# A change to a kernel

A Trainium2 kernel in raw Bass. Each change is traced through the code before it is run; then its result is given, and at the end why.

## The inputs

From the reference program:

~~~python
D_MODEL = 1024
BATCH = 1
SEQ = 256
DEPTH = 1
DEC_BATCH = 8
DEC_SEQ = 1
PAST_LEN = 2048
PAGE_SIZE = 128
N_META = 16
RET_HEADS = 4
RET_DK = 128
RET_DV = 256
RET_QK = RET_HEADS * RET_DK
RET_V = RET_HEADS * RET_DV
CHUNK = 128
LEAD_PAD = (-N_META) % CHUNK
ROPE_BASE = 10000.0
POOL_WINDOWS = (2, 4, 8, 16)
POOL_GROUPS = 4
POOL_GROUP_DIM = D_MODEL // 8
POOL_WIDTH = POOL_GROUPS * POOL_GROUP_DIM
POOL_BUF = max(POOL_WINDOWS) - 1
N_EXPERTS = 32
TOP_K = 4
D_FF = D_MODEL
SWIGLU_LIMIT = 7.0
SWIGLU_ALPHA = 1.702
MOE_BLOCK = 128
EPS = 1e-6
IN_WIDTHS = (RET_QK, RET_QK, RET_V, RET_V, POOL_WIDTH, D_MODEL, D_MODEL)
IN_TOTAL = sum(IN_WIDTHS)
IN_SPLITS = tuple(int(s) for s in np.cumsum(IN_WIDTHS)[:-1])
kernel_name = "gated_retention_pool_moe_step"
_drawn_inputs = setup_inputs
def setup_inputs(seed: int = 0) -> dict:
    key = jax.random.key(seed)
    ks = jax.random.split(key, 24)
    f32 = jnp.float32
    nrm = lambda k, shape, s: jax.random.normal(k, shape, f32) * s
    return {
        "x_prompt": nrm(ks[0], (BATCH, SEQ, D_MODEL), 1.0),
        "x_sample": nrm(ks[1], (DEC_BATCH, DEC_SEQ, D_MODEL), 1.0),
        "state_ret": nrm(ks[2], (DEPTH, DEC_BATCH, RET_HEADS, RET_DK, RET_DV), 0.5),
        "state_pool": nrm(ks[3], (DEPTH, DEC_BATCH, POOL_BUF, POOL_WIDTH), 1.0),
        "meta_tokens": nrm(ks[4], (N_META, D_MODEL), 1.0),
        "norm_mix": 1.0 + nrm(ks[5], (DEPTH, D_MODEL), 0.05),
        "w_in": nrm(ks[6], (DEPTH, D_MODEL, IN_TOTAL), D_MODEL ** -0.5),
        "ret_gn": 1.0 + nrm(ks[7], (DEPTH, RET_V), 0.05),
        "pool_w": nrm(ks[8], (DEPTH, POOL_GROUPS, POOL_GROUP_DIM, POOL_GROUP_DIM), POOL_GROUP_DIM ** -0.5),
        "pool_scale": 1.0 + nrm(ks[9], (DEPTH, POOL_WIDTH), 0.05),
        "w_ret_branch": nrm(ks[10], (DEPTH, RET_V, D_MODEL), RET_V ** -0.5),
        "w_pool_branch": nrm(ks[11], (DEPTH, POOL_WIDTH, D_MODEL), POOL_WIDTH ** -0.5),
        "w_out": nrm(ks[12], (DEPTH, D_MODEL, D_MODEL), D_MODEL ** -0.5),
        "norm_ffn": 1.0 + nrm(ks[13], (DEPTH, D_MODEL), 0.05),
        "w_router": nrm(ks[14], (DEPTH, D_MODEL, N_EXPERTS), D_MODEL ** -0.5),
        "b_router": nrm(ks[15], (DEPTH, N_EXPERTS), 0.01),
        "w_gate_up": nrm(ks[16], (DEPTH, N_EXPERTS, D_MODEL, 2 * D_FF), D_MODEL ** -0.5),
        "b_gate_up": nrm(ks[17], (DEPTH, N_EXPERTS, 2 * D_FF), 0.02),
        "w_down": nrm(ks[18], (DEPTH, N_EXPERTS, D_FF, D_MODEL), D_FF ** -0.5),
        "b_down": nrm(ks[19], (DEPTH, N_EXPERTS, D_MODEL), 0.02),
        "norm_final": 1.0 + nrm(ks[20], (D_MODEL,), 0.05),
    }
def setup_inputs(seed=0):
    import zlib
    import numpy as np
    out = dict(_drawn_inputs(seed))
    spreads = {}
    factors = {'b_gate_up': 5.648, 'b_down': 6.54}
    for name, (base, spread) in spreads.items():
        noise = np.random.default_rng([zlib.crc32(name.encode()), seed]).standard_normal(out[name].shape)
        drawn = base * np.exp(spread * noise) if base else spread * noise
        out[name] = __import__('jax').numpy.asarray(drawn.astype(out[name].dtype))
    for name, factor in factors.items():
        out[name] = (out[name] * factor).astype(out[name].dtype)
    return out
~~~

## The kernel

This version passes the check below. Parts that the changes do not touch are left out, as marked.

~~~python
from contextlib import ExitStack
import numpy as np
import concourse.bass as bass
from concourse import mybir
F32 = mybir.dt.float32
F32R = mybir.dt.float32r
I32 = mybir.dt.int32
U32 = mybir.dt.uint32
ALU = mybir.AluOpType
ACT = mybir.ActivationFunctionType
AX = mybir.AxisListType
P = 128
D = 1024
KD = D // P
NPR, NS, NM = 256, 8, 16
NT = NPR + NS
NA = NT + NM
H, DK, DV = 4, 128, 256
# ... lines 19 to 21 left out
NE = 32
TOPK = 4
CAP = 64
NPASS = -(-NT // CAP)
# ... lines 26 to 45 left out
T_POOL, T_YB, T_YA, T_OUT, T_END = 44, 48, 56, 64, 72
AUX_BANKS = {}
AUX_AFTER = {n: [] for n in range(-1, T_END)}
def _aux(after, name, banks):
    AUX_BANKS[name] = banks
    AUX_AFTER[after].append(name)
for _j in range(8):
# ... lines 53 to 58 stand in the diff
_aux(18, ("score", 1), (5,))
_aux(19, ("s_next", 0), (6, 7))
_aux(20, ("o", 0), (6, 7))
_aux(21, ("s_next", 1), (4, 5))
_aux(22, ("o", 1), (6, 7))
# ... lines 64 to 72 left out
    last = 0
# ... lines 74 to 77 left out
CHUNKS = ([("in", n) for n in range(0, N_IN, 2)] + [("pb", c) for c in range(2)]
# ... lines 79 to 82 left out
def last_tile(i):
    kind, c = CHUNKS[i]
    return {"in": c + 1, "pb": T_YB + 4 * c + 3, "ret": T_YA + 2 * c + 1, "out": T_OUT + 2 * c + 1}[kind]
# ... lines 86 to 97 stand in the diff
        o, w = CONST[name]
        c[:, o:o + w] = v
    i = np.arange(P, dtype=np.float32)
    put("ident", np.eye(P))
    put("before", np.triu(np.ones((P, P)), 1))
# ... lines 103 to 118 left out
    meta, of_row = np.zeros((P, 1), np.float32), np.zeros((P, NS), np.float32)
# ... lines 120 to 130 left out
def build(nc, ins, outs):
    x_prompt, x_sample, state_ret, state_pool, meta = (
        ins[n] for n in ("x_prompt", "x_sample", "state_ret", "state_pool", "meta_tokens"))
    y_prompt, y_sample, ret_prompt, pool_prompt, ret_sample, pool_sample = outs
    with ExitStack() as ctx:
        def sem(name):
            return ctx.enter_context(nc.semaphore(name))
# ... lines 138 to 140 left out
        def msb(name, n):
            return sb(name, n, F32, mixer_only)
# ... lines 143 to 161 left out
        consts = sb("consts", N_CONST)
        def const(name):
            o, w = CONST[name]
            return consts[:, o:o + w]
        ident, ones = const("ident"), const("ones")
        z_T = sb("z_T", KD * NT).rearrange("p (k t) -> p k t", k=KD)
        y_T = z_T
        normed = sb("normed", 3 * D).rearrange("p (t d) -> p t d", t=3)
        params = sb("params", 28 + 16 * NE)
        norm_mix, gn_w, pool_scale, norm_ffn = (params[:, a:b] for a, b in ((0, 8), (8, 16), (16, 20), (20, 28)))
        b_gu = params[:, 28:28 + 16 * NE].rearrange("p (e m) -> p e m", e=NE)
        small = sb("small", 128)
        stats = small[:, 0:24].rearrange("p (h s) -> p h s", h=H)
        moments = small[:, 24:32].rearrange("p (h s) -> p h s", h=H)
        spread = small[:, 32:36]
        sumsq, rms, rstd = small[:, 40:44], small[:, 44:47], small[:, 48:51]
# ... lines 178 to 181 left out
        beyond = small[0:1, 96:104]
        passes_f = small[0:1, 104:105]
        top_i = sb("top_i", 24, U32).rearrange("p (t j) -> p t j", t=3)
        top_f = sb("top_f", 24).rearrange("p (t j) -> p t j", t=3)
        passes_i = sb("passes_i", 4, I32)
# ... lines 187 to 193 stand in the diff
        q_T = qk[:, 0:H * NT].rearrange("p (h t) -> p h t", h=H)
# ... lines 195 to 200 stand in the diff
        v_few, k_few, k_meta = small_rows[:, 0:DV], small_rows[:, DV:DV + DK], small_rows[:, DV + DK:]
        o_s = normed[:, 2, 0:DV]
# ... lines 203 to 209 stand in the diff
        ret_s = rs.rearrange("p (s h v) -> p s h v", s=2, h=H)
        sc = msb("sc", 2 * H * P)
        scores = sc.rearrange("p (c h i) -> p c h i", c=2, h=H)
        qd_all = msb("qd", 2 * H * P)
# ... lines 214 to 218 left out
        squares = qk[:, D:2 * D]
# ... lines 220 to 231 left out
        g_T = sb("g_T", NT)
        g_b = sb("g_b", NT)
        out_sq = sb("out_sq", D)
        psum = ctx.enter_context(nc.psum_tensor("psum", [P, 8, 512], F32))
        def banks(a, n=1):
# ... lines 237 to 253 stand in the diff
            sem(n) for n in ("pooled_ready", "k_only_ready", "k_meta_ready", "few_cleared"))
        outer_read, o_s_ready, ret_out = sem("outer_read"), sem("o_s_ready"), sem("ret_out")
        spread_ready, spread_rooted = sem("spread_ready"), sem("spread_rooted")
        zeroed = sem("zeroed")
        h_turned, xn_ready = sem("h_turned"), sem("xn_ready")
        logits_done, neg_ready, exp_ready, chosen_ready, placed, passes_ready, place_ready = (
            sem(n) for n in ("logits_done", "neg_ready", "exp_ready", "chosen_ready", "placed", "passes_ready",
                             "place_ready"))
        dve_step, act_step, pool_step = sem("dve_step"), sem("act_step"), sem("pool_step")
        used, half_done = sem("used"), sem("half_done")
        one_hot_ready, pair_hot_ready, gated_ready, gathered, x_ready = (
            sem(n) for n in ("one_hot_ready", "pair_hot_ready", "gated_ready", "gathered", "x_ready"))
        raw_ready, hidden_turned, hidden_took, silu_ready, act_ready = (
            sem(n) for n in ("raw_ready", "hidden_turned", "hidden_took", "silu_ready", "act_ready"))
        gate_biased, gate_clipped, up_clipped = sem("gate_biased"), sem("gate_clipped"), sem("up_clipped")
        down_half, out_ready, gates_turned, g_T_ready, g_b_ready, scattered, y_added = (
            sem(n) for n in ("down_half", "out_ready", "gates_turned", "g_T_ready", "g_b_ready", "scattered", "y_added"))
        gated_turned = sem("gated_turned")
        bias_in = sem("bias_in")
        ffn_in, b_gu_in, gates_ready = (sem(n) for n in ("ffn_in", "b_gu_in", "gates_ready"))
        y_turned, y_sq, y_rms, y_rstd, y_ready = (
            sem(n) for n in ("y_turned", "y_sq", "y_rms", "y_rstd", "y_ready"))
        class Steps:
            def __init__(self, eng, s):
                self.eng, self.s, self.n, self.base = eng, s, 0, 0
            def __call__(self, ins):
                self.n += 1
                ins.then_inc(self.s, 1)
                return ins
            def wait(self):
                self.eng.wait_ge(self.s, self.n + self.base)
# ... lines 285 to 294 stand in the diff
        def chunk_slot(p, c):
            return (c if p is None else len(HEAD) + c) % RING
        def chunk_lap(r, p, c):
# ... lines 298 to 304 left out
        def load_chunk(sp, chunks, p, c):
# ... lines 306 to 308 left out
            if part == "gu":
                src = gu_w[bass.ds(e, 1), :, k, :].rearrange("a p f -> p (a f)")
                sp.dma_start(slot(s), src).then_inc(expert_in[s], 16)
            else:
                src = dn_w[bass.ds(e - 2, 1), :, 2 * k:2 * k + 2, :].rearrange("a p k f -> p (a k) f")
                sp.dma_start(slot(s).rearrange("p (k f) -> p k f", k=2), src).then_inc(expert_in[s], 16)
        block = ctx.enter_context(nc.Block())
        @block.sync
        def _(sp):
            w_in = ins["w_in"].rearrange("l (k p) n -> p (l k) n", p=P)
# ... lines 319 to 329 stand in the diff
                if i >= MIX_SLOTS:
                    sp.wait_ge(tile_done, last_tile(i - MIX_SLOTS) + 1)
                dst = slot(8 + s)
                if kind == "in":
# ... lines 334 to 336 left out
                elif kind == "pb":
                    src = w_pb[:, :, c * 512:c * 512 + 512]
                    dst = dst.rearrange("p (k n) -> p k n", k=PG)
                else:
# ... lines 341 to 349 stand in the diff
            for s in range(4):
                sp.wait_ge(state_out[s], 32)
            sp.wait_ge(stored, 16 * 3)
            for s in range(4, 8):
                load_chunk(sp, HEAD, None, s)
            for i in range(C_PB, len(CHUNKS)):
                mix_chunk(i)
            for s in range(MIX_SLOTS):
                sp.wait_ge(tile_done, last_tile(len(CHUNKS) - MIX_SLOTS + s) + 1)
                load_chunk(sp, HEAD, None, 8 + s)
            def stream(r, chunks, p, first=0):
                for c in range(first, len(chunks)):
                    sp.wait_ge(used, chunk_number(r, p, c) - RING + 1)
# ... lines 363 to 367 left out
            sp.wait_ge(passes_ready, 1)
            passes = sp.value_load(passes_i[0:1, 0:1], min_val=1, max_val=NPASS)
# ... lines 370 to 375 left out
            for t, (c0, n) in enumerate(TILES):
                sp.wait_ge(y_ready, t + 1)
                dst = y_sample.rearrange("b s d -> (b s) d") if t == 2 else y_prompt[0, c0:c0 + n, :]
                sp.dma_start(dst, normed[0:n, t, :]).then_inc(y_out, 16)
            sp.wait_ge(y_out, 16 * 3)
            sp.wait_ge(stored, 16 * 3)
            sp.wait_ge(ret_out, 16)
            for s in range(4):
                sp.wait_ge(state_out[s], 32)
# ... lines 385 to 396 stand in the diff
            pool.dma_start(hist[0:NS * PBUF, :], state_pool.rearrange("l b t c -> (l b t) c")).then_inc(hist_in, 16)
            for b in range(4):
                pool.dma_start(state_s[:, b], state_ret[0, b].rearrange("h d v -> d h v")).then_inc(state_in[b], 16)
            pool.dma_start(pool_w, ins["pool_w"].rearrange("l g c e -> c (l g) e")).then_inc(misc_in, 16)
            pool.dma_start(w_router, ins["w_router"].rearrange("l (k p) e -> p (l k) e", p=P)).then_inc(misc_in, 16)
            pool.dma_start(b_router[:, :], ins["b_router"].broadcast_to([P, NE])).then_inc(misc_in, 16)
            pool.dma_start(pool_sample[0, :, 0:PBUF - 1, :], state_pool[0, :, 1:PBUF, :]).then_inc(stored, 16)
            def only_k(b):
                if b >= 2:
                    pool.wait_ge(aux_done, AUX_AT[("outer", b - 2)] + 1)
                nc.gpsimd.tensor_scalar(k_only[:, b % 2], k_few, const("of_row")[:, b:b + 1], None,
                                        ALU.mult).then_inc(k_only_ready, 1)
            pool.wait_ge(consts_in, 16)
            pool.wait_ge(aux_took, AUX_AT[("k", 3)] + 1)
            nc.gpsimd.tensor_scalar(k_meta, k_few, const("meta_dec"), None, ALU.mult).then_inc(k_meta_ready, 1)
# ... lines 412 to 414 left out
            for g, w in enumerate(WINDOWS):
                pool.wait_ge(act_took, P0 + g + 1)
                src, lag = p_ext[:, g], 1
                for i in range(g + 1):
# ... lines 419 to 421 left out
                    step.wait()
# ... lines 423 to 426 left out
                step.wait()
# ... lines 428 to 448 left out
            pool.dma_start(pool_sample[0, :, PBUF - 1, :], p_rows[32:32 + NS, :]).then_inc(stored, 16)
            nc.gpsimd.memset(route[:, :, :, :], 0.0).then_inc(zeroed, 1)
            nc.gpsimd.memset(top_f[:, :, :], float(NE)).then_inc(zeroed, 1)
            pool.wait_ge(chosen_ready, 1)
            pool.wait_ge(xn_ready, 4)
            pool.dma_start(b_dn[0:NE, :], ins["b_down"].rearrange("l e d -> (l e) d")).then_inc(bias_in, 16)
            pool.dma_start(w_final[:, :], ins["norm_final"].rearrange("(a d) -> a d", a=1).broadcast_to([P, D])).then_inc(
                final_in, 16)
        @block.tensor
        def _(pe):
            mm = pe.matmul
            def aux(a):
# ... lines 461 to 463 left out
                kind, bank = a[0], AUX_BANKS[a][0]
                if kind == "v":
                    j = a[1]
                    pe.wait_ge(act_took, V0 + j + 1)
# ... lines 468 to 471 left out
                elif kind == "k":
                    j = a[1]
                    pe.wait_ge(roped, j + 1)
                    src = k_T[:, j]
# ... lines 476 to 481 stand in the diff
                    for g in range(PG):
                        last = pe.transpose(banks(bank)[:, g * P:g * P + n], hist[0:n, g * P:(g + 1) * P],
                                            ident[0:n, 0:n])
                elif kind == "s_meta":
# ... lines 486 to 500 left out
                elif kind == "o":
                    c = a[1]
                    before = ("s_meta",) if c == 0 else ("s_next", 0)
                    pe.wait_ge(aux_took, max(AUX_AT[("score", c)], AUX_AT[before]) + 1)
# ... lines 505 to 508 left out
                elif kind == "ptok":
                    pe.wait_ge(act_took, P0 + PG)
# ... lines 511 to 520 left out
                elif kind == "z_s":
                    pe.wait_ge(o_s_ready, 1)
                    for v in range(2):
                        last = pe.transpose(banks(bank)[:, v * P:(v + 1) * P], o_s[:, v * P:(v + 1) * P], ident)
                elif kind == "z":
                    j = a[1]
                    for t in range(2):
# ... lines 528 to 557 stand in the diff
                o = psum[:, n % 3]
                if n < N_IN:
                    i, width = n // 2, (NA if n < G0 else NT)
                    w = slot(8 + i % MIX_SLOTS).rearrange("p (k n) -> p k n", k=KD)
                    cols = (n % 2) * P
                    x, nk = u_T, KD
                elif n < T_YB:
                    width, nk = NT, 1
                    if n == T_POOL:
                        pe.wait_ge(misc_in, 3 * 16)
                    g = n - T_POOL
                    pe.wait_ge(pooled_ready, g + 1)
                    mm(o[:, 0:NT], pool_w[:, g], pooled[:, g], start=True, stop=True).then_inc(tile_done, 1)
                    continue
                elif n < T_YA:
# ... lines 573 to 575 left out
                    if d == 0:
                        pe.wait_ge(act_took, T_YB)
                else:
# ... lines 579 to 581 left out
                    x = z_T if n < T_OUT else gate_a
                    w = slot(8 + i % MIX_SLOTS).rearrange("p (k n) -> p k n", k=KD)
                    if n == T_YA:
                        pe.wait_ge(aux_took, AUX_AT[("z", 7)] + 1)
# ... lines 586 to 597 stand in the diff
                if 25 <= n < 25 + NS:
                    read_state(n - 25)
            for t, (c0, n) in enumerate(TILES):
# ... lines 601 to 612 stand in the diff
                              start=k == 0, stop=k == KD - 1)
            last.then_inc(logits_done, 1)
            pe.wait_ge(chosen_ready, 1)
            before = const("before")
# ... lines 617 to 688 left out
            def one_pass(r):
# ... lines 690 to 707 left out
                with pe.Fori(1, NPAIR) as p:
# ... lines 709 to 723 left out
                    for c in range(2 * KD, 3 * KD):
                        use_gate_up(r, p, c, 1)
                        if c == 2 * KD + 2:
                            pe.wait_ge(out_ready, 2 * NPAIR * r + 2 * p)
                            pe.wait_ge(hidden_took, NE * r + 2 * p + 1)
# ... lines 729 to 732 left out
                pe.wait_ge(act_ready, NE * r + NE)
# ... lines 734 to 740 left out
                pe.wait_ge(hidden_took, NE * r + NE)
# ... lines 742 to 744 left out
            passes = pe.value_load(passes_i[0:1, 0:1], min_val=1, max_val=NPASS)
# ... lines 746 to 748 left out
            pe.wait_ge(y_added, ADDS * passes + 1)
            for t, (c0, n) in enumerate(TILES):
                for d in range(KD):
                    last = pe.transpose(banks(2 * t, 2)[0:n, d * P:(d + 1) * P], y_T[:, d, c0:c0 + n], ident)
                last.then_inc(y_turned, 1)
        @block.scalar
# ... lines 755 to 774 stand in the diff
                if n < K0:
                    if n >= 2:
                        act_e.wait_ge(aux_done, AUX_AT[("v", n - 2)] + 1)
                    last = nc.scalar.copy(v_T[:, n % 2], ps[:, 0:NA])
                elif n < P0:
                    j = n - K0
                    if j >= 2:
                        act_e.wait_ge(roped, j - 1)
# ... lines 783 to 792 left out
                elif n < GB0:
                    if n == GA0:
                        act_e.wait_ge(aux_took, AUX_AT[("o", 1)] + 1)
                    last = A(gate_a[:, n - GA0], ps[:, 0:NT], ACT.Sigmoid)
                elif n < N_IN:
                    if n == GB0:
                        act_e.wait_ge(aux_done, AUX_AT[("outer", NS - 1)] + 1)
                    last = A(gate_b[:, n - GB0], ps[:, 0:NT], ACT.Sigmoid)
                else:
                    g = n - T_POOL
                    last = A(pooled[:, g], ps[:, 0:NT], ACT.Copy, scale=pool_scale[:, g:g + 1])
                last.then_inc(act_took, 1)
                if n in ROOT_AFTER:
# ... lines 806 to 831 stand in the diff
            for t, (_, n) in enumerate(TILES):
                A(expd[0:n, t], logits[0:n, t], ACT.Exp, bias=neg_top[0:n, t:t + 1]).then_inc(exp_ready, 1)
            A(sumsq[0:1, 0:1], sumsq[0:1, 0:1], ACT.Silu)
            def take_x(r, g):
                for half in range(2):
                    act_e.wait_ge(gathered, 2 * GATHERS * r + 2 * g + 1 + half)
                    nc.scalar.copy(x_T[:, 4 * half:4 * half + 4].rearrange("p k j c -> p (k j c)"),
                                   psum[:, half]).then_inc(x_ready, 1)
            def take_hidden(r, p, j, last):
                act_e.wait_ge(half_done, NE * r + 2 * p + j + 1)
                nc.scalar.copy(h_raw[:, j, 0:512], psum[:, 2 * j]).then_inc(raw_ready, 1)
                act_e.wait_ge(used, last + 1)
                nc.scalar.copy(h_raw[:, j, 512:D], psum[:, 2 * j + 1]).then_inc(raw_ready, 1)
            def silu(r, p, j):
                act_e.wait_ge(gate_clipped, NE * r + 2 * p + j + 1)
                A(hs[:, :, :], hg[:, :, :], ACT.Silu, scale=ALPHA).then_inc(silu_ready, 1)
            def take_gates(r, p):
                act_e.wait_ge(gated_turned, NPAIR * r + p + 1)
                nc.scalar.copy(g_T[:, :], psum[:, 2, 0:NT]).then_inc(g_T_ready, 1)
            def take_down(r, p, last):
                act_e.wait_ge(down_half, NPAIR * r + p + 1)
                nc.scalar.copy(out_sb[:, 0:512], psum[:, 4]).then_inc(out_ready, 1)
                act_e.wait_ge(used, last + 1)
                nc.scalar.copy(out_sb[:, 512:D], psum[:, 5]).then_inc(out_ready, 1)
            def one_pass(r):
                take_x(r, 0)
                act_e.wait_ge(gates_turned, r + 1)
                nc.scalar.copy(g_b[0:NE, :], psum[0:NE, 3, 0:NT]).then_inc(g_b_ready, 1)
# ... lines 860 to 875 left out
            act_e.wait_ge(passes_ready, 1)
            passes = act_e.value_load(passes_i[0:1, 0:1], min_val=1, max_val=NPASS)
            with act_e.Fori(1, NPASS) as r:
                with act_e.If(passes > r):
                    one_pass(r)
            for t, (_, n) in enumerate(TILES):
                act_e.wait_ge(y_turned, t + 1)
# ... lines 883 to 889 stand in the diff
            V = nc.vector
            step = Steps(dve, dve_step)
            def aux(a):
                i = AUX_AT[a]
                dve.wait_ge(aux_done, i + 1)
                kind, bank = a[0], AUX_BANKS[a][0]
                ps = banks(bank)
# ... lines 897 to 902 left out
                elif kind == "k":
                    j = a[1]
                    c = slice(j * P, (j + 1) * P)
                    V.tensor_scalar(k_tok[:, :, c], ps[:, 0:2 * P].rearrange("p (t c) -> p t c", t=2),
                                    const("k_dec")[:, j:j + 1], None, ALU.mult)
# ... lines 908 to 913 stand in the diff
                        last = V.tensor_reduce(hist_sum[:, g], rows_g[:, :, PBUF - w + 1:], AX.X, ALU.add)
                elif kind == "s_meta":
                    last = V.tensor_copy(ret_s[:, 0], psum[:, bank:bank + H, 0:DV])
                elif kind == "score":
# ... lines 918 to 937 left out
                elif kind == "z_s":
                    dve.wait_ge(act_took, GA0)
# ... lines 940 to 942 left out
                    step.wait()
# ... lines 944 to 950 left out
            def group_norm(i, ps, heads):
                for h in range(heads):
                    step(V.bn_stats(stats[:, h], ps[:, h * DV:(h + 1) * DV]))
                step.wait()
# ... lines 955 to 958 left out
                step(V.reciprocal(spread[:, 0:heads], spread[:, 0:heads]))
                step.wait()
                for h in range(heads):
# ... lines 962 to 981 stand in the diff
                    step(V.scalar_tensor_tensor(y, y, s, const("sin"), ALU.mult, ALU.mult))
                    step.wait()
                    if j < H:
                        V.tensor_tensor(k_T[:, j], x, y, ALU.add).then_inc(roped, 1)
                    else:
# ... lines 987 to 991 left out
                        V.tensor_tensor(q_T[:, h], x[:, 0:NT], y[:, 0:NT], ALU.add).then_inc(roped, 1)
                        if h == H - 1:
                            dve.wait_ge(roped, 8)
                elif T_YB <= n < T_YA:
                    d = n - T_YB
                    dve.wait_ge(tile_done, n + 1)
                    dve.wait_ge(act_took, N_IN)
                    V.tensor_tensor(gate_b[:, d], psum[:, n % 3, 0:NT], gate_b[:, d], ALU.mult).then_inc(dve_took, 1)
                elif T_YA <= n:
                    d = n - T_YA
                    dve.wait_ge(tile_done, n + 1)
                    if d == 0:
                        dve.wait_ge(dve_took, T_YA - T_YB)
                    step(V.tensor_tensor(gate_a[:, d], psum[:, n % 3, 0:NT], gate_a[:, d], ALU.mult))
                    step.wait()
                    V.tensor_tensor(gate_a[:, d], gate_a[:, d], gate_b[:, d], ALU.add).then_inc(dve_took, 1)
                for a in AUX_AFTER[n]:
                    aux(a)
                if n == 33:
# ... lines 1011 to 1020 stand in the diff
            dve.wait_ge(logits_done, 1)
            dve.wait_ge(zeroed, 3)
            for t, (_, n) in enumerate(TILES):
                step(V.scalar_tensor_tensor(logits[0:n, t], psum[0:n, 1, t * NE:(t + 1) * NE], rstd[0:n, t:t + 1],
                                            b_router[0:n, :], ALU.mult, ALU.add))
            step.wait()
            for t, (_, n) in enumerate(TILES):
                step(V.max(top[0:n, t], logits[0:n, t]))
            step.wait()
# ... lines 1030 to 1034 left out
            step.wait()
            for t, (_, n) in enumerate(TILES):
                step(V.tensor_copy(top_f[0:n, t], top_i[0:n, t]))
            step.wait()
# ... lines 1039 to 1043 left out
            step.wait()
# ... lines 1045 to 1064 left out
            iota = const("iota").rearrange("p (t j c) -> p t j c", t=1, j=1).broadcast_to([P, 3, 2, CAP])
# ... lines 1066 to 1087 left out
            step(V.tensor_scalar(beyond, const("passes")[0:1], most, None, ALU.is_lt))
# ... lines 1089 to 1092 left out
            def bias(e, m0):
# ... lines 1094 to 1144 left out
            passes = dve.value_load(passes_i[0:1, 0:1], min_val=1, max_val=NPASS)
# ... lines 1146 to 1164 left out
def kernel(**inputs):
# ... lines 1166 to 1171 left out
    ins = {n[3:]: nc.dram_tensor(n, a.shape, F32, kind="ExternalInput").ap() for n, a in arrays.items()}
# ... lines 1173 to 1176 left out
~~~

## The check

Each version is built for the chip and then run in the instruction-level simulator with its race detector on. The run must end, and the outputs must be finite and agree with the reference within bounds. A version can fail by a data race, a semaphore race, a deadlock, NaN or inf, wrong values, a read of memory that it has not written, or a refusal by the build. The simulator fills memory that was never written with NaN and refuses most reads of bytes that still belong to an earlier tile.

## Change 1, to the kernel above

~~~diff
--- before.py
+++ after.py
@@ -53,6 +53,7 @@
     _aux(_j + 1, ("v", _j), (4 + _j % 2,))
 for _j in range(4):
     _aux(_j + 10, ("k", _j), (4 + _j % 2,))
+_aux(4, ("b_gu",), (7,))
 _aux(9, ("hist",), (6,))
 _aux(15, ("s_meta",), (4, 5, 6, 7))
 _aux(17, ("score", 0), (4,))
@@ -86,12 +87,13 @@
 ROOT_AFTER = {21: 0, 23: 1, 34: 2}
 CONST = {}
 _o = 0
-for _n, _w in (("ident", 128), ("before", 128), ("ones", 128), ("twin", CAP), ("iota", CAP), ("experts", NE), ("passes", 8),
+for _n, _w in (("ident", 128), ("eps", 4), ("before", 128), ("ones", 128), ("twin", CAP), ("iota", CAP), ("experts", NE), ("passes", 8),
                ("cos", NA), ("sin", NA), ("mask", H * P), ("q_dec", H * P), ("k_dec", H), ("meta_dec", 1),
-               ("of_row", NS), ("eps", 1)):
+               ("of_row", NS)):
     CONST[_n] = (_o, _w)
     _o += _w
 N_CONST = _o + (-_o) % 4
+EARLY = CONST["before"][0]
 def constants():
     c = np.zeros((P, N_CONST), np.float32)
     def put(name, v):
@@ -187,7 +189,7 @@
         route = sb("route", 5 * 3 * NE).rearrange("p (a t e) -> p a t e", a=5, t=3)
         logits, expd, chosen, gates, gates_s = (route[:, a] for a in range(5))
         place = sb("place", 3 * (NE + 2)).rearrange("p (t e) -> p t e", t=3)
-        tok = msb("tok", 3 * D).rearrange("p (t d) -> p t d", t=3)
+        x_kept = msb("x_kept", KD * NT).rearrange("p (k t) -> p k t", k=KD)
         u_T = msb("u_T", KD * NA).rearrange("p (k t) -> p k t", k=KD)
         xn_T = u_T[:, :, 0:NT]
         qk = msb("qk", H * NT + H * NA)
@@ -195,6 +197,7 @@
         k_T = qk[:, H * NT:].rearrange("p (h t) -> p h t", h=H)
         gate_a = qk[:, 0:KD * NT].rearrange("p (k t) -> p k t", k=KD)
         vk = msb("vk", 2 * D + 2 * H * DK + DV + 2 * DK)
+        tok = vk[:, 0:3 * D].rearrange("p (t d) -> p t d", t=3)
         v_tok = vk[:, 0:2 * D].rearrange("p (t v) -> p t v", t=2)
         k_tok = vk[:, 2 * D:2 * D + 2 * H * DK].rearrange("p (t d) -> p t d", t=2)
         small_rows = vk[:, 2 * D + 2 * H * DK:]
@@ -203,7 +206,9 @@
         gate_b = vk[:, 0:KD * NT].rearrange("p (k t) -> p k t", k=KD)
         p_ext_all = msb("p_ext", PG * (NM + NPR))
         p_ext = p_ext_all.rearrange("p (g t) -> p g t", g=PG)
-        win = msb("win", 2 * (NM + NPR)).rearrange("p (s t) -> p s t", s=2)
+        win_all = msb("win", 2 * (NM + NPR))
+        win = win_all.rearrange("p (s t) -> p s t", s=2)
+        rstd_row = win_all[:, 0:NA]
         pooled = msb("pooled", PG * NT).rearrange("p (g t) -> p g t", g=PG)
         rs = msb("rs", 2 * H * DV)
         rows = rs[:, 0:D]
@@ -237,17 +242,18 @@
             return psum[:, a:a + n].rearrange("p b c -> p (b c)")
         def h_tok(t):
             return banks((4, 6)[t], 2)
-        consts_in, x_in, rows_in, hist_in, misc_in, final_in = (
-            sem(n) for n in ("consts_in", "x_in", "rows_in", "hist_in", "misc_in", "final_in"))
+        x_in = [sem(f"x_in{t}") for t in range(3)]
+        ident_in, consts_in, rows_in, hist_in, misc_in, final_in = (
+            sem(n) for n in ("ident_in", "consts_in", "rows_in", "hist_in", "misc_in", "final_in"))
         wmix_in = [sem(f"wmix_in{s}") for s in range(MIX_SLOTS)]
         state_in = [sem(f"state_in{s}") for s in range(4)]
         state_out = [sem(f"state_out{s}") for s in range(4)]
         expert_in = [sem(f"expert_in{s}") for s in range(RING)]
         stored, y_out = sem("stored"), sem("y_out")
-        cleared, x_scaled, sq_done, rms_done = (
-            sem(n) for n in ("cleared", "x_scaled", "sq_done", "rms_done"))
-        params_turned, params_ready, x_turned, u_ready = (
-            sem(n) for n in ("params_turned", "params_ready", "x_turned", "u_ready"))
+        cleared, sq_done, rms_done, rstd_ready, rstd_turned, rstd_row_ready = (
+            sem(n) for n in ("cleared", "sq_done", "rms_done", "rstd_ready", "rstd_turned", "rstd_row_ready"))
+        params_turned, params_ready, x_turned, u_ready, kept = (
+            sem(n) for n in ("params_turned", "params_ready", "x_turned", "u_ready", "kept"))
         tile_done, act_took, dve_took = sem("tile_done"), sem("act_took"), sem("dve_took")
         aux_done, aux_took, roped = sem("aux_done"), sem("aux_took"), sem("roped")
         pooled_ready, k_only_ready, k_meta_ready, few_cleared = (
@@ -285,10 +291,8 @@
         def wait_taken(eng, n):
             if n < T_YB:
                 eng.wait_ge(act_took, n + 1)
-            elif n < T_OUT:
+            else:
                 eng.wait_ge(dve_took, n - T_YB + 1)
-            else:
-                eng.wait_ge(act_took, T_YB + n - T_OUT + 1)
         TILES = ((0, P), (P, P), (2 * P, NS))
         gu_w = ins["w_gate_up"].rearrange("l e (k p) f -> (l e) p k f", p=P)
         dn_w = ins["w_down"].rearrange("l e (k p) f -> (l e) p k f", p=P)
@@ -319,11 +323,11 @@
             w_pb = ins["w_pool_branch"].rearrange("l (k p) n -> p (l k) n", p=P)
             w_ret = ins["w_ret_branch"].rearrange("l (k p) n -> p (l k) n", p=P)
             w_out = ins["w_out"].rearrange("l (k p) n -> p (l k) n", p=P)
-            sp.dma_start(tok[:, 0:2, :], x_prompt[0].rearrange("(t p) d -> p t d", p=P)).then_inc(x_in, 16)
-            sp.dma_start(consts[:, :], ins["consts"]).then_inc(consts_in, 16)
-            sp.wait_ge(cleared, 1)
-            sp.dma_start(tok[0:NS, 2, :], x_sample.rearrange("b s d -> (b s) d")).then_inc(x_in, 16)
-            sp.dma_start(tok[32:32 + NM, 2, :], meta).then_inc(x_in, 16)
+            for t in range(2):
+                sp.dma_start(tok[:, t, :], x_prompt[0, t * P:(t + 1) * P, :]).then_inc(x_in[t], 16)
+            sp.wait_ge(cleared, 2)
+            sp.dma_start(tok[0:NS, 2, :], x_sample.rearrange("b s d -> (b s) d")).then_inc(x_in[2], 16)
+            sp.dma_start(tok[NS:NS + NM, 2, :], meta).then_inc(x_in[2], 16)
             def mix_chunk(i):
                 kind, c = CHUNKS[i]
                 s = i % MIX_SLOTS
@@ -341,9 +345,10 @@
                     src = (w_ret if kind == "ret" else w_out)[:, :, c * 256:c * 256 + 256]
                     dst = dst.rearrange("p (k n) -> p k n", k=KD)
                 sp.dma_start(dst, src).then_inc(wmix_in[s], 16)
-            sp.wait_ge(rows_in, 4 * 16)
             for i in range(C_PB):
                 mix_chunk(i)
+                if i == 1:
+                    sp.dma_start(consts[:, EARLY:], ins["consts"][:, EARLY:]).then_inc(consts_in, 16)
                 if MIX_SLOTS + 2 <= i < MIX_SLOTS + 6:
                     load_chunk(sp, HEAD, None, i - MIX_SLOTS - 2)
             sp.wait_ge(o_s_ready, 1)
@@ -385,12 +390,11 @@
         @block.gpsimd
         def _(pool):
             step = Steps(pool, pool_step)
-            nc.gpsimd.memset(tok[0:64, 2, :], 0.0).then_inc(cleared, 1)
+            nc.gpsimd.memset(small[:, 0:4], 1.0).then_inc(cleared, 1)
+            nc.gpsimd.memset(tok[:, 2, :], 0.0).then_inc(cleared, 1)
             nc.gpsimd.memset(place[:, :, :], FAR).then_inc(zeroed, 1)
             nc.gpsimd.memset(k_few[:, :], 0.0).then_inc(few_cleared, 1)
             nc.gpsimd.memset(q_only[:, :, :, :], 0.0).then_inc(few_cleared, 1)
-            for o, name, n in ((0, "norm_mix", 8), (8, "ret_gn", 8), (16, "pool_scale", 4), (20, "norm_ffn", 8)):
-                pool.dma_start(rows[o:o + n, 0:P], ins[name].rearrange("l (a p) -> (l a) p", p=P)).then_inc(rows_in, 16)
             bg = ins["b_gate_up"].rearrange("l e (m p) -> (l e m) p", p=P)
             pool.dma_start(rows[:, P:5 * P].rearrange("r (c p) -> r c p", c=4),
                            bg.rearrange("(c r) p -> r c p", r=P)).then_inc(b_gu_in, 16)
@@ -476,6 +480,10 @@
                     pe.transpose(banks(bank)[:, 0:P], src[:, 0:P], ident)
                     pe.transpose(banks(bank)[:, P:2 * P], src[:, P:2 * P], ident)
                     last = pe.transpose(banks(bank)[0:NS + NM, 2 * P:3 * P], src[:, NPR:NA], ident)
+                elif kind == "b_gu":
+                    pe.wait_ge(b_gu_in, 16)
+                    for c in range(4):
+                        last = pe.transpose(banks(bank)[:, c * P:(c + 1) * P], rows[:, (1 + c) * P:(2 + c) * P], ident)
                 elif kind == "hist":
                     pe.wait_ge(hist_in, 16)
                     n = NS * PBUF
@@ -528,30 +536,26 @@
                         last = pe.transpose(banks(bank)[:, t * P:(t + 1) * P], normed[:, t, j * P:(j + 1) * P], ident)
                 last.then_inc(aux_done, 1)
             def read_state(b):
-                if b == 0:
-                    pe.wait_ge(params_ready, 2)
                 pe.wait_ge(aux_took, AUX_AT[("outer", b)] + 1)
                 for h in range(H):
                     last = mm(psum[32 * h:32 * h + 32, 3, 0:DV], q_only[:, h, b], state_s[:, b % 4, h], start=b == 0,
                               stop=b == NS - 1)
                 last.then_inc(outer_read, 1)
-            pe.wait_ge(consts_in, 16)
+            pe.wait_ge(ident_in, 16)
             pe.wait_ge(rows_in, 4 * 16)
-            pe.transpose(psum[:, 0, 0:28], rows[0:28, 0:P], ident[0:28, 0:28]).then_inc(params_turned, 1)
-            for k in range(KD):
-                if k == 0:
-                    pe.wait_ge(x_scaled, 3)
-                if k >= 4:
-                    pe.wait_ge(u_ready, 2 * (k - 3))
-                for t, n in enumerate((P, P, 48)):
-                    last = pe.transpose(psum[:, 4 + k % 4, t * P:t * P + n], normed[0:n, t, k * P:(k + 1) * P],
-                                        ident[0:n, 0:n])
-                last.then_inc(x_turned, 1)
-            pe.wait_ge(b_gu_in, 16)
-            for c in range(4):
-                last = pe.transpose(psum[:, 3, c * P:(c + 1) * P], rows[:, (1 + c) * P:(2 + c) * P], ident)
-            last.then_inc(params_turned, 1)
-            pe.wait_ge(u_ready, 2 * KD)
+            pe.transpose(psum[:, 7, 384:412], rows[0:28, 0:P], ident[0:28, 0:28]).then_inc(params_turned, 1)
+            for t in range(3):
+                pe.wait_ge(x_in[t], 32 if t == 2 else 16)
+                for k in range(KD):
+                    if t == 0 and k == KD - 1:
+                        pe.wait_ge(params_ready, 1)
+                    last = pe.transpose(psum[:, k, t * P:(t + 1) * P], tok[:, t, k * P:(k + 1) * P], ident)
+                    if t == 2:
+                        last.then_inc(x_turned, 1)
+            pe.wait_ge(rstd_ready, 1)
+            for t, n in enumerate((P, P, NS + NM)):
+                mm(psum[:, 5 + t, 384:384 + n], rstd[:, t:t + 1].broadcast_to([P, P]), ident[:, 0:n], start=True,
+                   stop=True).then_inc(rstd_turned, 1)
             for n in range(T_END):
                 if n >= 3:
                     wait_taken(pe, n - 3)
@@ -586,12 +590,14 @@
                     if n == T_OUT:
                         pe.wait_ge(dve_took, T_OUT - T_YB)
                 pe.wait_ge(wmix_in[i % MIX_SLOTS], 16 * (i // MIX_SLOTS + 1))
+                if n == 0:
+                    pe.wait_ge(kept, 1)
+                if n == 1:
+                    pe.wait_ge(kept, KD)
                 for k in range(nk):
+                    if n == 0:
+                        pe.wait_ge(u_ready, k + 1)
                     last = mm(o[:, 0:width], w[:, k, cols:cols + P], x[:, k, 0:width], start=k == 0, stop=k == nk - 1)
-                    if n >= T_OUT and k == 0:
-                        for t, (c0, m) in enumerate(TILES):
-                            mm(o[:, c0:c0 + m], tok[0:m, t, d * P:(d + 1) * P], ident[0:m, 0:m], start=False,
-                               stop=False)
                 last.then_inc(tile_done, 1)
                 for a in AUX_AFTER[n]:
                     aux(a)
@@ -601,12 +607,13 @@
                 bank = (4, 6, 3)[t]
                 if t == 0:
                     wait_taken(pe, T_END - 1)
+                    pe.wait_ge(consts_in, 16)
                 for d in range(KD):
                     o = banks(bank, 2)[0:n, d * P:(d + 1) * P] if t < 2 else psum[0:n, 3 if d < 4 else 0,
                                                                                  (d % 4) * P:(d % 4 + 1) * P]
                     last = pe.transpose(o, y_T[:, d, c0:c0 + n], ident)
                 last.then_inc(h_turned, 1)
-            pe.wait_ge(dve_took, T_END - T_YB)
+            pe.wait_ge(act_took, T_YB + T_END - T_OUT)
             for t, (c0, n) in enumerate(TILES):
                 for k in range(KD):
                     last = mm(psum[0:n, 1, t * NE:(t + 1) * NE], xn_T[:, k, c0:c0 + n], w_router[:, k],
@@ -755,20 +762,22 @@
         def _(act_e):
             step = Steps(act_e, act_step)
             A = nc.scalar.activation
-            act_e.wait_ge(x_in, 48)
-            for t, n in enumerate((P, P, 48)):
-                step(A(squares[0:n], tok[0:n, t], ACT.Square, accum_out=sumsq[0:n, t:t + 1]))
-                step.wait()
-            act_e.wait_ge(consts_in, 16)
-            for t, n in enumerate((P, P, 48)):
-                A(rms[0:n, t:t + 1], sumsq[0:n, t:t + 1], ACT.Sqrt, bias=const("eps")[0:n], scale=1.0 / D).then_inc(
-                    rms_done, 1)
-            act_e.wait_ge(params_ready, 1)
+            act_e.dma_start(consts[:, 0:EARLY], ins["consts"][:, 0:EARLY]).then_inc(ident_in, 16)
+            for o, name, n in ((0, "norm_mix", 8), (8, "ret_gn", 8), (16, "pool_scale", 4), (20, "norm_ffn", 8)):
+                act_e.dma_start(rows[o:o + n, 0:P], ins[name].rearrange("l (a p) -> (l a) p", p=P)).then_inc(rows_in, 16)
+            act_e.wait_ge(cleared, 1)
+            step(A(small[:, 1:2], small[:, 0:1], ACT.Sqrt))
+            for t in range(3):
+                act_e.wait_ge(x_in[t], 32 if t == 2 else 16)
+                A(squares, tok[:, t], ACT.Square, accum_out=sumsq[:, t:t + 1]).then_inc(sq_done, 1)
+                act_e.wait_ge(sq_done, t + 1)
+            act_e.wait_ge(ident_in, 16)
+            A(rms, sumsq[:, 0:3], ACT.Sqrt, bias=const("eps")[:, 0:1], scale=1.0 / D).then_inc(rms_done, 1)
             for k in range(KD):
                 act_e.wait_ge(x_turned, k + 1)
-                A(u_T[:, k, 0:NT], psum[:, 4 + k % 4, 0:NT], ACT.Copy, scale=norm_mix[:, k:k + 1]).then_inc(u_ready, 1)
-                A(u_T[:, k, NT:NA], psum[:, 4 + k % 4, 288:304], ACT.Copy, scale=norm_mix[:, k:k + 1]).then_inc(
-                    u_ready, 1)
+                if k >= 5:
+                    act_e.wait_ge(rstd_turned, k - 4)
+                nc.scalar.copy(x_kept[:, k], psum[:, k, 0:NT]).then_inc(kept, 1)
             for n in range(T_YB):
                 act_e.wait_ge(tile_done, n + 1)
                 ps = psum[:, n % 3]
@@ -806,26 +815,27 @@
                     i = ROOT_AFTER[n]
                     heads = 1 if i == 2 else H
                     act_e.wait_ge(spread_ready, i + 1)
-                    A(spread[:, 0:heads], moments[:, 0:heads, 1], ACT.Sqrt, bias=const("eps")).then_inc(
+                    A(spread[:, 0:heads], moments[:, 0:heads, 1], ACT.Sqrt, bias=const("eps")[:, 0:1]).then_inc(
                         spread_rooted, 1)
             for n in range(T_OUT, T_END):
-                act_e.wait_ge(tile_done, n + 1)
-                nc.scalar.copy(y_T[:, n - T_OUT], psum[:, n % 3, 0:NT]).then_inc(act_took, 1)
+                act_e.wait_ge(dve_took, n - T_YB + 1)
+                A(xn_T[:, n - T_OUT], y_T[:, n - T_OUT], ACT.Copy, scale=norm_ffn[:, n - T_OUT:n - T_OUT + 1]).then_inc(
+                    act_took, 1)
             act_e.wait_ge(ret_out, 16)
             for t, (_, n) in enumerate(TILES):
                 act_e.wait_ge(h_turned, t + 1)
                 if t:
-                    act_e.wait_ge(sq_done, t)
+                    act_e.wait_ge(sq_done, 3 + t)
                 if t < 2:
                     A(z_sq[0:n], h_tok(t), ACT.Square, accum_out=sumsq[0:n, t:t + 1]).then_inc(sq_done, 1)
                 else:
                     A(z_sq[0:n, 0:512], psum[0:n, 3], ACT.Square, accum_out=sumsq[0:n, 2:3]).then_inc(sq_done, 1)
                     A(z_sq[0:n, 512:], psum[0:n, 0], ACT.Square, accum_out=sumsq[0:n, 3:4]).then_inc(sq_done, 1)
-            act_e.wait_ge(sq_done, 4)
+            act_e.wait_ge(sq_done, 7)
             A(sumsq[0:NS, 2:3], sumsq[0:NS, 2:3], ACT.Identity, bias=sumsq[0:NS, 3:4]).then_inc(sq_done, 1)
-            act_e.wait_ge(sq_done, 5)
-            for t, (_, n) in enumerate(TILES):
-                A(rms[0:n, t:t + 1], sumsq[0:n, t:t + 1], ACT.Sqrt, bias=const("eps")[0:n], scale=1.0 / D).then_inc(
+            act_e.wait_ge(sq_done, 8)
+            for t, (_, n) in enumerate(TILES):
+                A(rms[0:n, t:t + 1], sumsq[0:n, t:t + 1], ACT.Sqrt, bias=const("eps")[0:n, 0:1], scale=1.0 / D).then_inc(
                     rms_done, 1)
             act_e.wait_ge(neg_ready, 1)
             act_e.wait_ge(zeroed, 3)
@@ -883,7 +893,7 @@
                 A(out_sq[0:n], banks(2 * t, 2)[0:n], ACT.Square, accum_out=sumsq[0:n, t:t + 1]).then_inc(y_sq, 1)
                 act_e.wait_ge(y_sq, t + 1)
             for t, (_, n) in enumerate(TILES):
-                A(rms[0:n, t:t + 1], sumsq[0:n, t:t + 1], ACT.Sqrt, bias=const("eps")[0:n], scale=1.0 / D).then_inc(
+                A(rms[0:n, t:t + 1], sumsq[0:n, t:t + 1], ACT.Sqrt, bias=const("eps")[0:n, 0:1], scale=1.0 / D).then_inc(
                     y_rms, 1)
         @block.vector
         def _(dve):
@@ -908,6 +918,8 @@
                     if j == 0:
                         dve.wait_ge(few_cleared, 1)
                     last = V.tensor_copy(k_few[32 * j:32 * j + NS + NM], ps[0:NS + NM, 2 * P:3 * P])
+                elif kind == "b_gu":
+                    last = V.tensor_copy(params[:, 28:28 + 512], ps)
                 elif kind == "hist":
                     for g, w in enumerate(WINDOWS):
                         rows_g = ps[:, g * P:g * P + NS * PBUF].rearrange("p (b t) -> p b t", b=NS)
@@ -962,20 +974,24 @@
                     last = V.tensor_scalar(normed[:, i, h * DV:(h + 1) * DV], ps[:, h * DV:(h + 1) * DV],
                                            moments[:, h, 0:1], spread[:, h:h + 1], ALU.subtract, ALU.mult)
                 return last
-            dve.wait_ge(rms_done, 3)
-            for t, n in enumerate((P, P, 48)):
-                step(V.reciprocal(rstd[0:n, t:t + 1], rms[0:n, t:t + 1]))
-            step.wait()
-            for t, n in enumerate((P, P, 48)):
-                V.tensor_scalar(normed[0:n, t], tok[0:n, t], rstd[0:n, t:t + 1], None, ALU.mult).then_inc(x_scaled, 1)
             dve.wait_ge(params_turned, 1)
-            V.tensor_copy(params[:, 0:28], psum[:, 0, 0:28]).then_inc(params_ready, 1)
-            dve.wait_ge(params_turned, 2)
-            V.tensor_copy(params[:, 28:28 + 512], psum[:, 3]).then_inc(params_ready, 1)
+            V.tensor_copy(params[:, 0:28], psum[:, 7, 384:412]).then_inc(params_ready, 1)
+            dve.wait_ge(rms_done, 1)
+            V.reciprocal(rstd, rms).then_inc(rstd_ready, 1)
+            for t, n in enumerate((P, P, NS + NM)):
+                dve.wait_ge(rstd_turned, t + 1)
+                V.tensor_copy(rstd_row[:, t * P:t * P + n], psum[:, 5 + t, 384:384 + n]).then_inc(rstd_row_ready, 1)
+            dve.wait_ge(rstd_row_ready, 3)
+            for k in range(KD):
+                dve.wait_ge(x_turned, k + 1)
+                V.scalar_tensor_tensor(u_T[:, k], psum[:, k, 0:NA], norm_mix[:, k:k + 1], rstd_row, ALU.mult,
+                                       ALU.mult).then_inc(u_ready, 1)
             for n in range(T_OUT):
                 if K0 <= n < P0:
                     j = n - K0
                     dve.wait_ge(act_took, n + 1)
+                    if j == 0:
+                        dve.wait_ge(consts_in, 16)
                     s = DK ** -0.5 if j < H else 1.0
                     x, y = rope_x[:, j % 2], rope_y[:, j % 2]
                     step(V.scalar_tensor_tensor(x, x, s, const("cos"), ALU.mult, ALU.mult))
@@ -1011,10 +1027,10 @@
                     dve.wait_ge(outer_read, NS)
                     group_norm(2, psum[:, 3, 0:DV], 1).then_inc(o_s_ready, 1)
             for n in range(T_OUT, T_END):
-                dve.wait_ge(act_took, T_YB + n - T_OUT + 1)
-                V.tensor_scalar(xn_T[:, n - T_OUT], y_T[:, n - T_OUT], norm_ffn[:, n - T_OUT:n - T_OUT + 1], None,
-                                ALU.mult).then_inc(dve_took, 1)
-            dve.wait_ge(rms_done, 6)
+                dve.wait_ge(tile_done, n + 1)
+                V.tensor_tensor(y_T[:, n - T_OUT], psum[:, n % 3, 0:NT], x_kept[:, n - T_OUT], ALU.add).then_inc(
+                    dve_took, 1)
+            dve.wait_ge(rms_done, 4)
             for t, (_, n) in enumerate(TILES):
                 step(V.reciprocal(rstd[0:n, t:t + 1], rms[0:n, t:t + 1]))
             step.wait()
~~~

### Trace

1. Hunks in order.
- Aux table: `("b_gu",)` after tile 4, bank 7. Consts: `eps` widened to 4 and placed second, `EARLY` = 128 + 4 = 132.
- Buffers: `tok` becomes `vk[:, 0:3*D]`; new `x_kept` (2112 words); `rstd_row` is `win_all[:, 0:NA]`.
- Semaphores: `x_in` three of them; `ident_in`, `rstd_ready`, `rstd_turned`, `rstd_row_ready`, `kept` new; `x_scaled` gone. `wait_taken` uses `dve_took` from T_YB on.
- SP: two x loads, sample and meta rows now at 0:8 and 8:24, late consts after chunk 1, no `rows_in` wait.
- Pool: memsets of `small[:, 0:4]` and all of `tok[:, 2]`; parameter loads move to ACT.
- PE: raw x transposed into banks 0-7, rstd broadcast by matmul, residual matmuls removed.
- ACT: full-height squares, one rms, `x_kept`, later xn. DVE: rstd, `rstd_row`, u_T, residual add.

2. Space and aliases. `vk` holds 2048+1024+256+256 = 3584 words, `tok` needs 3072, so `k_few` (after 3072+256) is clear of the `tok[:, 2]` memset. The old `tok` was 3072 words, `x_kept` is 2112, so mixer space shrinks. `win_all` is 544 words, `rstd_row` takes 280. Lines 143 to 161, with the allocator, are left out; nothing printed contradicts the layout.

3. Could `v_tok` overwrite `tok` too early? Its first write is DVE's aux v0 after tile 1, behind `act_took` and `aux_done`. PE's transposes precede tile 0 in matmul program order, and ACT passed `sq_done` 3 before its copies. Closed. `win` is written by Pool after `act_took` P0+1, long after `u_ready` 8 was met by PE's tile 0. `x_kept` is read by DVE at T_OUT, after PE took `kept` 8 at n=1.

4. Input tile 2. Pool's memsets give `cleared` 1 then 2; SP waits for 2 before both row loads, each adding 16 to `x_in[2]`, and both readers wait for 32. ACT waits for 1 before reading `small[:, 0:1]`. Can the second memset's increment stand in for the first? Each Q7 core finishes its share of the first before the second, and an instruction completes only when all eight have finished, so completion order follows. The existing `few_cleared` wait of 1 against two memsets has the same shape. Meta rows 8:24 become columns 264:280 = NT:NA, matching `psum[:, k, 0:NA]`.

5. Parameters. ACT loads four row blocks, `rows_in` reaches 64, PE transposes to bank 7 columns 384:412, DVE copies. PE waits `params_ready` 1 before t=0, k=7, the first further bank-7 write. Does DVE read `norm_mix` as a pointer scalar too soon after its own copy? The Trainium skill's vector engine page says same-engine read-after-write needs a semaphore. DVE waits `x_turned` 1, incremented by t=2, k=0, which PE issues after taking `params_ready`. That chain closes it. ACT's `pool_scale` and `norm_ffn` reads come through later tiles.

6. rstd. Squares bring `sq_done` to 1, 2, 3; rms reads `sumsq[:, 0:3]` after 3; `rms_done` = 1; DVE's reciprocal gives `rstd_ready`. Rows 24..127 of tile 2 are zero, so rms there is sqrt(eps), finite. The matmul yields sum over k of rstd[k]·ident[k, j] = rstd[j] on every partition, K=128, M=128, N=128, 128, 24. The stationary operand has step 0, an ordinary later-dim element step; no stated rule bars it. DVE copies each into `rstd_row` and waits for 3 before using it. u_T's op has one PSUM tensor input, one SBUF.

7. PSUM in the prelude. PE's rstd matmuls write banks 5, 6, 7 at 384 up. ACT copies bank 5 after `rstd_turned` 1, bank 6 after 2, bank 7 after 3; DVE reads u only after all three. So no PE write meets a reader. Tile 0 writes bank 0 after `kept` 1 and `u_ready` 1; tile 1 waits `kept` 8, with `u_ready` 8 already taken in tile 0's k loop. Bank 3 for `read_state` is free by the same waits, which replace the removed `params_ready` 2.

8. ACT's `x_kept` copies and DVE's u_T ops both read bank k, with only `x_turned` common to them. Can both read one bank at once? Yes: ACT at k=5 may meet DVE's `rstd_row` copy of bank 5, or DVE may catch up with it. The Trainium skill's PSUM page says read against read of one bank and quadrant collides on the chip. In the check, however, neither access writes, so no value can change by their order; whether its detector counts such a pair is not shown. This stays open as a risk.

9. Late constants. ACT needs `eps` and PE `ident`, both in the first 132 columns under `ident_in`. DVE waits `consts_in` at K0 before cos and sin, Pool already waits, and PE waits before `before`. DVE's v aux body is left out; the printed hist body uses no constant. SP issues the load after chunk 1 without depending on any compute tile.

10. Aux b_gu. It follows v3 in `AUX_AFTER[4]`. Its rows arrive under `b_gu_in` 16; Pool's DMA has only memsets before it. `params[:, 28:540]` receives 512 columns. `ret_s`, aliasing `rows`, is first written by s_meta after tile 15, after b_gu on both PE and DVE. The common aux waits are left out.

11. Output tail. DVE adds `x_kept` after `tile_done` and takes `dve_took` to 24; ACT waits n−T_YB+1, i.e. 17 for the first and 24 for the last, and `act_took` ends at 48+8 = 56, exactly PE's wait. y_T aliases z_T: the first T_OUT matmul already waited `dve_took` 16, so z_T's readers are done. Bank n%3 reuse follows `dve_took`.

12. Later counts. `sq_done`: base 3, t=0 gives 4, t=1 waits 4 and gives 5, t=2 waits 5 and gives 7, Identity gives 8; the waits 7 and 8 agree. `rms_done` ends at 1+3 = 4, as DVE waits. ACT's single `step` merely raises `act_step` by one, and `Steps.n` follows.

13. `normed` is no longer filled at the start. The z transposes read rows 0 and 1, written over all 1024 columns by four heads of `group_norm`; `o_s` reads 256 columns, written on 128 partitions from bank 3, whose four 32-row blocks are all written. No stale read remains.

14. Forecast: a pass. The riskiest new access is the shared reading of banks by ACT and DVE; its writers are held off by `pe.wait_ge(kept, KD)` and `act_e.wait_ge(rstd_turned, k - 4)`. If it fails, a bank conflict there is the likeliest cause, ahead of a refusal over the step-0 weights.

Verdict before the run: it passes the check (chance of passing: 70 in 100).

### Result

The version failed with a data race.

~~~text
PsumBankConflict: PSUM bank conflict (core 0): Activation READ(psum) and the earlier DVE READ(psum) both use PSUM bank 5, partitions 0-31, and nothing orders them: the earlier instruction is DVE instruction #3 and engine Activation is only synchronized with DVE instructions through #2.
Prior Instruction I-3473 : DVE TensorCopy wait:S[rstd_turned]>=1 out=[dt.float32@win_set:[[544, 128], [1, 128]]] in=[dt.float32@psum_set+2944:[[4096, 128], [1, 128]]]  update:S[rstd_row_ready]++1
Current Instruction I-3044 : ACT TensorCopy wait:S[rstd_turned]>=1 out=[dt.float32@x_kept_set+1320:[[2112, 128], [1, 264]]] in=[dt.float32@psum_set+2560:[[4096, 128], [1, 264]]]  update:S[kept]++1
~~~

## Trying a fix

Step 8 found this: the message's bank 5 pair is the first `rstd_row` copy (DVE #3) and the `x_kept` copy at k=5, both waiting only `rstd_turned` 1. Step 8's `u_T` reads of bank k have the same gap. Both orders need a wait.

~~~diff
--- before.py
+++ after.py
@@ -777,5 +777,5 @@
                 act_e.wait_ge(x_turned, k + 1)
                 if k >= 5:
-                    act_e.wait_ge(rstd_turned, k - 4)
+                    act_e.wait_ge(rstd_row_ready, k - 4)
                 nc.scalar.copy(x_kept[:, k], psum[:, k, 0:NT]).then_inc(kept, 1)
             for n in range(T_YB):
@@ -985,4 +985,5 @@
             for k in range(KD):
                 dve.wait_ge(x_turned, k + 1)
+                dve.wait_ge(kept, k + 1)
                 V.scalar_tensor_tensor(u_T[:, k], psum[:, k, 0:NA], norm_mix[:, k:k + 1], rstd_row, ALU.mult,
                                        ALU.mult).then_inc(u_ready, 1)
~~~

Banks 5 to 7 now go from the `rstd_row` copy to `x_kept` to `u_T`; banks 0 to 4 go from `x_kept` to `u_T`. All three `rstd_row` copies precede the `u_T` loop, so no cycle of waits forms, and PE's write to each bank stays ordered through DVE's copy. No semaphore or space is added. The remaining risk is a second fault in the later, partly unprinted code that this one hid. Chance of passing: 80 in 100.

The patched version passed the check.

The run confirms that the bank 5 conflict is gone and that the patched program passes; it was not run on a chip. The patch cures the fault and keeps all of the change. It gives up the overlap of ACT's and DVE's reads within one bank; different banks may still overlap. `dve.wait_ge(x_turned, k + 1)` is now implied by the `kept` wait. No run tested the `kept` hunk alone. The pair did not wait "only `rstd_turned` 1": ACT had also waited `x_turned` 6 and DVE `rms_done` 1, but none of these waits orders one read after the other.

## Why change 1 failed

The deciding rule is bank by 32-partition quadrant, from the Trainium skill's PSUM page: disjoint columns do not separate two reads. Before the change DVE's prelude read only banks 0 and 3 of PSUM and ACT's only banks 4 to 7.

A chip would be harmed when the reads overlap: the page measures ScalarE read against VectorE read as raising `PSUM_COLLISION`, with wrong data read.

The trace in hindsight. Step 8 named the pair and cited the page that calls it a collision. It then left it "open as a risk", arguing that "neither access writes, so no value can change by their order". That was assumed: the page says colliding reads mostly return wrong data, and the run shows that the check's data-race class includes a PSUM bank conflict between two reads. Two waits on the same `rstd_turned` value showed the missing order before the run.

Step 8's remark that only `x_turned` is common to the u_T ops and the copies holds for banks 0 to 4; for banks 5 to 7 both engines have also waited on `rstd_turned`, which orders neither read after the other. For the bank 5 pair that it named next, the shared release is `rstd_turned` 1, which it did not say.

Step 7 tested only PE's writes against the readers. Step 14 then named `pe.wait_ge(kept, KD)` and `act_e.wait_ge(rstd_turned, k - 4)` as keeping PE's writes apart from the reads, which they do for ACT's reads; neither orders the two reads, and its forecast of a pass was false. In the patched version, waits on `rstd_row_ready` and `kept` order the reads themselves.

To carry over. When a change makes ScalarE and VectorE both read one PSUM bank in the same 32-partition quadrant, look for a wait that orders one read after the other's completion; disjoint columns, or one shared producer semaphore, do not order them.
